# A change to a kernel

A Trainium2 kernel in raw Bass. Each change is traced through the code before it is run; then its result is given, and at the end why.

## The inputs

From the reference program:

~~~python
D_MODEL = 1024
BATCH = 1
SEQ = 256
DEPTH = 2
N_META = 16
A_HEADS = 8
A_HEAD_DIM = 64
KV_LATENT = 128
IDX_HEADS = 8
IDX_DIM = 64
TOPK_MAX = 256
Q_BLOCK = 128
R_HEADS = 4
R_QK_DIM = 64
R_V_DIM = 128
R_CHUNK = 128
ROPE_BASE = 10000.0
N_EXPERTS = 64
N_GROUPS = 8
TOP_GROUPS = 4
TOP_K = 8
D_EXPERT = 256
D_SHARED = 256
ROUTE_SCALE = 2.5
MOE_BLOCK = 128
DN_ALPHA = (2 * DEPTH) ** 0.25
DN_BETA = (8 * DEPTH) ** -0.25
EPS = 1e-6
IN_COLS = (A_HEADS * A_HEAD_DIM, KV_LATENT, IDX_HEADS * IDX_DIM, IDX_DIM, IDX_HEADS,
           R_HEADS * R_QK_DIM, R_HEADS * R_QK_DIM, R_HEADS * R_V_DIM, R_HEADS * R_V_DIM)
D_IN = sum(IN_COLS)
SPLIT_POINTS = tuple(int(v) for v in np.cumsum(IN_COLS)[:-1])
V_COL_START = SPLIT_POINTS[6]
V_COL_END = SPLIT_POINTS[7]
MIX_WIDTH = A_HEADS * A_HEAD_DIM + R_HEADS * R_V_DIM
kernel_name = "hymba_dsa_retnet_deepnorm_moe"
_drawn_inputs = setup_inputs
def setup_inputs(seed: int = 0) -> dict:
    key = jax.random.key(seed)
    ks = jax.random.split(key, 24)
    L = DEPTH
    def nrm(k, shape, scale):
        return jax.random.normal(k, shape, jnp.float32) * scale
    x = nrm(ks[0], (BATCH, SEQ, D_MODEL), 1.0)
    meta_tokens = nrm(ks[1], (N_META, D_MODEL), 1.0)
    w_in = nrm(ks[2], (L, D_MODEL, D_IN), D_MODEL ** -0.5)
    w_in = w_in.at[:, :, V_COL_START:V_COL_END].multiply(DN_BETA)
    w_uk = nrm(ks[3], (L, A_HEADS, A_HEAD_DIM, KV_LATENT), KV_LATENT ** -0.5)
    w_uv = nrm(ks[4], (L, A_HEADS, KV_LATENT, A_HEAD_DIM), KV_LATENT ** -0.5 * DN_BETA)
    kv_norm_w = 1.0 + nrm(ks[5], (L, KV_LATENT), 0.02)
    ret_norm_w = 1.0 + nrm(ks[6], (L, R_HEADS * R_V_DIM), 0.02)
    w_o = nrm(ks[7], (L, MIX_WIDTH, D_MODEL), MIX_WIDTH ** -0.5 * DN_BETA)
    ln1_g = 1.0 + nrm(ks[8], (L, D_MODEL), 0.02)
    ln1_b = nrm(ks[9], (L, D_MODEL), 0.02)
    w_router = nrm(ks[10], (L, D_MODEL, N_EXPERTS), D_MODEL ** -0.5)
    router_bias = nrm(ks[11], (L, N_EXPERTS), 0.01)
    w_gate = nrm(ks[12], (L, N_EXPERTS, D_MODEL, D_EXPERT), D_MODEL ** -0.5)
    w_up = nrm(ks[13], (L, N_EXPERTS, D_MODEL, D_EXPERT), D_MODEL ** -0.5)
    w_down = nrm(ks[14], (L, N_EXPERTS, D_EXPERT, D_MODEL), D_EXPERT ** -0.5 * DN_BETA)
    ws_gate = nrm(ks[15], (L, D_MODEL, D_SHARED), D_MODEL ** -0.5)
    ws_up = nrm(ks[16], (L, D_MODEL, D_SHARED), D_MODEL ** -0.5)
    ws_down = nrm(ks[17], (L, D_SHARED, D_MODEL), D_SHARED ** -0.5 * DN_BETA)
    ln2_g = 1.0 + nrm(ks[18], (L, D_MODEL), 0.02)
    ln2_b = nrm(ks[19], (L, D_MODEL), 0.02)
    return {"x": x, "meta_tokens": meta_tokens, "w_in": w_in, "w_uk": w_uk, "w_uv": w_uv,
            "kv_norm_w": kv_norm_w, "ret_norm_w": ret_norm_w, "w_o": w_o,
            "ln1_g": ln1_g, "ln1_b": ln1_b, "w_router": w_router, "router_bias": router_bias,
            "w_gate": w_gate, "w_up": w_up, "w_down": w_down,
            "ws_gate": ws_gate, "ws_up": ws_up, "ws_down": ws_down,
            "ln2_g": ln2_g, "ln2_b": ln2_b}
def setup_inputs(seed=0):
    import zlib
    import numpy as np
    out = dict(_drawn_inputs(seed))
    spreads = {}
    factors = {'kv_norm_w': 8.0, 'ret_norm_w': 3.068}
    for name, (base, spread) in spreads.items():
        noise = np.random.default_rng([zlib.crc32(name.encode()), seed]).standard_normal(out[name].shape)
        drawn = base * np.exp(spread * noise) if base else spread * noise
        out[name] = __import__('jax').numpy.asarray(drawn.astype(out[name].dtype))
    for name, factor in factors.items():
        out[name] = (out[name] * factor).astype(out[name].dtype)
    return out
~~~

## The kernel

This version passes the check below. Parts that the changes do not touch are left out, as marked.

~~~python
from contextlib import ExitStack
import numpy as np
import concourse.bass as bass
from concourse import mybir
F32 = mybir.dt.float32
I32 = mybir.dt.int32
ALU = mybir.AluOpType
ACT = mybir.ActivationFunctionType
AX = mybir.AxisListType.X
D = 1024
SEQ = 256
DEPTH = 2
META = 16
T = META + SEQ
# ... lines 15 to 17 left out
R_HEADS, R_QK, R_V = 4, 64, 128
E, GROUPS, TOP_GROUPS = 64, 8, 4
F = 256
# ... lines 21 to 23 left out
KC = D // 128
CHUNKS = [(0, 16), (16, 128), (144, 128)]
KEYS = [16, 144, 272]
CAP = 64
EXTRA = 4
ROUNDS = 1 + EXTRA
PAIRS = E // 2
ROW = D + E
# ... lines 32 to 38 left out
QUERIES = [[0, 1, 2], [1, 2]]
FIRST = [0, META]
def tally(rows):
    at, tables = 0, []
# ... lines 43 to 70 left out
NORMS = [(0, 0), (0, 1), (1, 0), (1, 1)]
NORM_ORDER = dict(TURN_ORDER)
NORM_ORDER[(1, 1)] = [1, 2]
NORM = dict(zip(NORMS, tally([NORM_ORDER[i] for i in NORMS])))
NORM_HALF = dict(zip(NORMS[:3], tally([[n for n in NORM_ORDER[i] if n] for i in NORMS[:3]])))
# ... lines 76 to 80 left out
SUM_BANKS = [(4,), (0, 1), (2, 3)]
EXTRA_SUMS = [EXTRA * 5, EXTRA * 9]
SCORED = [3, 5]
SHARED = tally([[1, 2] + ([0] if l == 0 else []) for l in range(DEPTH)])
# ... lines 85 to 95 left out
LATENT = [[(0, [0])] + [(g + 1, list(range(1 + 4 * g, 5 + 4 * g))) for g in range(4)],
# ... lines 97 to 100 left out
N_CONST = sum(n for _, n in CONSTS)
def shape_constants():
    p = np.arange(128)
    c = {"ident": np.eye(128), "ones": np.ones((128, 128)), "alpha": ALPHA * np.eye(128)}
    half = R_QK // 2
# ... lines 106 to 123 left out
def decoder_kernel(nc, a, out):
    ctx = ExitStack()
    with ctx:
        def sb(name, shape, dt=F32):
            return ctx.enter_context(nc.sbuf_tensor(name, shape, dt))
        def sem(name):
            return ctx.enter_context(nc.semaphore(name))
        bank = [ctx.enter_context(nc.psum_tensor(f"bank{i}", [128, 512], F32)) for i in range(8)]
        ring = sb("ring", [128, 6, 4096])
        const = sb("const", [128, N_CONST])
        h_tok = sb("h_tok", [128, 3, D])
        hT = sb("hT", [128, KC, T])
        ln_par = sb("ln_par", [128, 2, D])
# ... lines 137 to 165 left out
        def carve(sizes):
            at, views = 0, {}
# ... lines 168 to 197 left out
        xhat = [region[:, at:at + 3072].rearrange("p (b n) -> p b n", b=3) for at in (9143, 9192)]
        mo = carve([("xg", 2 * ROW), ("xgT", 2 * 1024), ("y", 2 * 1024), ("selg", 2 * T), ("left", T),
# ... lines 200 to 206 left out
        xg = mo["xg"].rearrange("p (b n) -> p b n", b=2)
# ... lines 208 to 220 left out
        k, at = {}, 0
# ... lines 222 to 230 left out
        const_in = sem("const_in")
# ... lines 232 to 238 left out
        ws_down_in = sem("ws_down_in")
        ws_gate_up_in = sem("ws_gate_up_in")
        ln_par_in = sem("ln_par_in")
# ... lines 242 to 295 left out
        xhat_act = sem("xhat_act")
        xhat_dve = sem("xhat_dve")
        h_ready_tok = sem("h_ready_tok")
        hT_turned = sem("hT_turned")
        hT_act = sem("hT_act")
        hT_dve = sem("hT_dve")
# ... lines 302 to 307 stand in the diff
        score_ready = sem("score_ready")
        chosen_ready = sem("chosen_ready")
        gates_ready = sem("gates_ready")
        chosen_turned = sem("chosen_turned")
        left_ready = sem("left_ready")
        list_step = sem("list_step")
# ... lines 314 to 316 left out
        count_ready = sem("count_ready")
        shared_done = sem("shared_done")
        shared_sig = sem("shared_sig")
        hid_ready = sem("hid_ready")
        hid_turned = sem("hid_turned")
        shared_ready = sem("shared_ready")
# ... lines 323 to 328 left out
        scattered = sem("scattered")
# ... lines 330 to 361 left out
        def meta_quads(b, cols, rows=META):
            return [bank[b][32 * q:32 * q + rows, 0:cols] for q in range(4)]
        block = ctx.enter_context(nc.Block())
        @block.sync
        def _(sp):
# ... lines 367 to 369 left out
            def load_key(l):
                for c0, c1, at in KEY_PARTS:
                    src = w_in_v[l:l + 1, :, :, c0:c1].rearrange("l p k n -> (l p) k n")
                    sp.dma_start(in_slot(KEY)[:, :, at:at + c1 - c0], src).then_inc(w_in_in[KEY], 16)
# ... lines 374 to 399 left out
            sp.dma_start(const[:, 0:128], a["consts"][:, 0:128]).then_inc(ident_in, 16)
            sp.dma_start(h_tok[:, 1, :], x_v[:, 0, :]).then_inc(h_in[1], 16)
            load_in(0, V, 0, 4)
            sp.dma_start(h_tok[:, 2, :], x_v[:, 1, :]).then_inc(h_in[2], 16)
            load_in(0, V, 4, KC, v_rest_in)
            sp.dma_start(h_tok[0:META, 0, :], a["meta_tokens"]).then_inc(h_in[0], 16)
# ... lines 406 to 408 left out
            for l in range(DEPTH):
# ... lines 410 to 422 left out
                sp.dma_start(wsd, wsd_v[l:l + 1].rearrange("l p j n -> (l p) j n")).then_inc(ws_down_in, 16)
# ... lines 424 to 431 left out
                if l == 0:
                    sp.dma_start(h_rows[0:META, D:ROW], gates[0:META, 0, :]).then_inc(gates_stored, 16)
# ... lines 434 to 449 left out
                if l + 1 < DEPTH:
                    with sp.Else():
                        def skip_rounds(s):
                            sp.wait_ge(slot_in[s], (l * ROUNDS + 1) * 256)
                            sp.sem_inc(slot_in[s], 256 * EXTRA)
                        load_next_in(l + 1, l * ROUNDS, skip_rounds)
            for n in (1, 2):
                sp.wait_ge(out_ready, n)
                sp.dma_start(out_v[:, n - 1, :], h_tok[:, n, :]).then_inc(out_stored, 16)
            sp.wait_ge(out_stored, 32)
        @block.tensor
        def _(pe):
            ident = k["ident"]
            mm = pe.matmul
            def turn_h(event, n):
                t0, w = CHUNKS[n]
                if event == "start":
                    pe.wait_ge(h_in[n], 16)
                    rows = h_tok[0:w, n, :].rearrange("t (p k) -> t k p", k=KC)
                else:
                    pe.wait_ge(xhat_act, NORM[event][n])
                    if n:
                        pe.wait_ge(xhat_dve, NORM_HALF[event][n])
                    rows = xhat[event[1]][0:w, n, :].rearrange("t (p k) -> t k p", k=KC)
                for half, b in enumerate(TURN_BANKS[event][n]):
                    per = KC if n == 0 else 4
                    for j in range(per):
                        last = pe.transpose(bank[b][:, j * w:(j + 1) * w], rows[:, half * 4 + j, :], ident[0:w, 0:w])
# ... lines 478 to 482 left out
            def turn_lists(g):
                hold_here(pe, list_step, g * (CAP // 4) + CAP // 4)
                own = ident[0:64, 0:64].rearrange("p (q e) -> p e q", e=2)
                for e in range(2):
                    last = mm(bank[7][64 * e:64 * e + 64, 0:PAIRS], mo["list"][0:64, :], own[:, e, :], start=True, stop=True)
                last.then_inc(list_turned, 1)
            def scatter(l, u, n, half, stop=False):
                if n == 0:
                    for q, o in enumerate(meta_quads(SUM_BANKS[0][0], 256)):
                        last = mm(o, selg[:, u, 0:META], y_sb[:, u, q * 256:(q + 1) * 256], start=False, stop=stop,
                                  skip_group_check=True)
                else:
                    t0, w = CHUNKS[n]
# ... lines 496 to 502 stand in the diff
                    rows = xg[:, u, 0:D].rearrange("s (p k) -> s k p", k=KC)
                    for j in range(4):
                        last = pe.transpose(bank[7][:, j * 128:(j + 1) * 128], rows[:, 4 * part + j, :], ident)
                    last.then_inc((xta_done, xtb_done)[part], 1)
# ... lines 507 to 511 left out
                def two_pairs(i, first=False, final=False):
                    for u in range(2):
# ... lines 514 to 533 left out
                            pe.wait_ge(ht_ready, g * 32 + p)
                        if not ends:
                            pe.wait_ge(gathered[1 - u], past * (16 * 16) + ((i + u) * 16 + 16))
                            turn_x(1 - u, 0)
                        if not opens:
# ... lines 539 to 549 stand in the diff
                        for j in range(2):
                            last = pe.transpose(bank[7][:, j * 128:(j + 1) * 128], mo["h"][:, j * 128:(j + 1) * 128], ident)
                        last.then_inc(ht_done, 1)
                        if not opens:
# ... lines 554 to 559 stand in the diff
                        for half in range(2):
                            if not opens or half:
                                pe.wait_ge(y_ready, g * 64 + p * 2 + half)
                            for j in range(2):
                                for e in range(2):
                                    last = mm(bank[6][64 * e:64 * e + 64, :],
                                              mo["h2"][:, j * 128 + 64 * e:j * 128 + 64 * e + 64],
                                              w[:, e, j, half * 512:(half + 1) * 512], start=(j == 0), stop=(j == 1))
# ... lines 568 to 573 stand in the diff
                two_pairs(PAIRS // 2 - 1, final=True)
                pe.reg_add(rounds_run, rounds_run, 1)
            def last_sums(l, r, done, value):
                pe.wait_ge(y_ready, (l * ROUNDS + r) * 64 + 64)
                pe.wait_ge(selg_ready, (l * ROUNDS + r) * 32 + 32)
                for n, half in SUM_ORDER[l]:
                    scatter(l, 1, n, half, stop=True).then_inc(done, 1)
                hold_here(pe, done, value)
                pe.sem_inc(scattered, 1)
# ... lines 583 to 585 left out
            for l in range(DEPTH):
                before = "start" if l == 0 else (l - 1, 1)
                lo = FIRST[l]
# ... lines 589 to 593 left out
                def project_tokens(name, k0=0, k1=KC):
# ... lines 595 to 597 left out
                    for kk in range(k0, k1):
# ... lines 599 to 602 left out
                        else:
                            for q, o in enumerate(meta_quads(b, 128, 32)):
# ... lines 605 to 703 left out
                def out_latent(at, group, members):
                    n, cols = jobs[members[0]][0], 128 * len(members)
                    pe.wait_ge(prob_copied, jb + members[-1] + 1)
                    if at >= 2:
                        pe.wait_ge(olat_ready, LATENT_BASE[l] + at - 1)
# ... lines 709 to 766 left out
                def ret_values(n):
                    t0, w = CHUNKS[n]
                    b = bank[RET_BANK[n]]
                    if n == 0:
                        for h in range(R_HEADS):
                            rows = slice(32 * h, 32 * h + 32)
# ... lines 773 to 820 left out
                for n, half in MIXED[l]:
                    project_out(n, half, range(4, KC)).then_inc(mix_done, 1)
# ... lines 823 to 847 left out
                def turn_hidden(n):
                    t0, w = CHUNKS[n]
                    pe.wait_ge(hid_ready, SHARED[l][n])
# ... lines 851 to 860 left out
                turn_scores(QUERIES[l][:-1], 0)
# ... lines 862 to 869 left out
                pe.wait_ge(const_in, 16)
                pe.wait_ge(chosen_ready, l + 1)
                ch = rows3["chosen"]
                for n in QUERIES[l]:
                    t0, w = CHUNKS[n]
                    pe.transpose(bank[4][0:64, t0:t0 + w], ch[0:w, n, :], ident[0:w, 0:w])
                for n in QUERIES[l]:
                    last = mm(bank[4][:, 448:512], k["ones"][0:CHUNKS[n][1], :], ch[0:CHUNKS[n][1], n, :],
                              start=(n == QUERIES[l][0]), stop=(n == 2))
# ... lines 879 to 882 left out
                def open_sums(n):
                    t0, w = CHUNKS[n]
                    if n == 0:
                        for q, o in enumerate(meta_quads(SUM_BANKS[0][0], 256)):
                            mm(o, k["alpha"][0:w, 0:w], h_tok[0:w, 0, q * 256:(q + 1) * 256], start=True, stop=False,
                               skip_group_check=True)
                    else:
# ... lines 890 to 926 stand in the diff
                        hold_here(pe, ht_ready, (l * ROUNDS + r) * 32)
                        turn_lists(l * ROUNDS + r)
                        round_(l, r)
                        last_sums(l, r, extra_done, EXTRA_SUMS[0] * l + r * len(SUM_ORDER[l]))
                if l + 1 < DEPTH:
                    with pe.Else():
                        for s, per in ((gates_used, 32), (gu_done, 32), (xta_done, 32), (xtb_done, 32), (ht_done, 32),
                                       (y_done, 64), (list_turned, 1)):
                            pe.wait_ge(s, l * (ROUNDS * per) + per)
                            pe.sem_inc(s, EXTRA * per)
                        pe.sem_inc(extra_done, EXTRA_SUMS[l])
                        pe.wait_ge(scattered, l * SCATTERS + 33)
                        pe.sem_inc(scattered, EXTRA * 32)
        @block.scalar
        def _(act):
            def copy(o, i, s):
                act.activation(o, i, ACT.Copy).then_inc(s, 1)
            def rows_to_features(event, n):
# ... lines 945 to 951 left out
                for kk in range(4):
                    last = act.activation(hT[:, kk, t0:t0 + w], b[:, kk * w:(kk + 1) * w], ACT.Identity,
                                          scale=ln_gT[:, ph, l, kk:kk + 1], bias=ln_bT[:, ph, l, kk:kk + 1])
                last.then_inc(hT_act, 1)
            def normalise(l, ph, n):
                act.wait_ge(ln_shift_ready, NORM[(l, ph)][n])
                w = CHUNKS[n][1]
                scale, bias = ln_rstd[0:w, n:n + 1], ln_shift[0:w, n:n + 1]
# ... lines 960 to 967 left out
                last.then_inc(xhat_act, 1)
# ... lines 969 to 982 left out
            def round_(l, r):
                g = l * ROUNDS + r
                def turned(q, u):
                    act.wait_ge(xta_done, g * 32 + q + 1)
                    act.activation(xgT[:, u, 0:4, :], bank[7][:, :].rearrange("p (k s) -> p k s", k=4), ACT.Copy)\
                        .then_inc(xta_ready, 1)
                def two_pairs(i, first=False, final=False):
                    for u in range(2):
                        p = i * 2 + u
                        if not (first and u == 0):
                            act.wait_ge(ha_ready, g * 32 + p)
                        act.wait_ge(gu_done, g * 32 + p + 1)
                        act.activation(mo["sg"], bank[5][:, 0:F], ACT.Sigmoid).then_inc(sig_ready, 1)
                        if not (final and u == 1):
                            turned(p + 1, 1 - u)
                        if not (first and u == 0):
                            act.wait_ge(scattered, l * SCATTERS + r * 32 + p)
                        for half in range(2):
                            act.wait_ge(y_done, g * 64 + p * 2 + half + 1)
                            act.activation(y_sb[:, u, half * 512:(half + 1) * 512], bank[6][:, :], ACT.Copy)\
                                .then_inc(y_ready, 1)
                turned(0, 0)
                two_pairs(0, first=True)
                with act.Fori(1, PAIRS // 2 - 1) as i:
                    two_pairs(i)
                two_pairs(PAIRS // 2 - 1, final=True)
            rows_to_features("start", 1)
            rows_to_features("start", 2)
            for l in range(DEPTH):
# ... lines 1012 to 1037 left out
                if l:
                    act.wait_ge(h_ready_tok, NORM[(l - 1, 1)][0])
# ... lines 1040 to 1063 left out
                def probs(m):
                    n, h = jobs[m]
                    at = next(j for j, (_, members) in enumerate(LATENT[l]) if m in members)
                    group, members = LATENT[l][at]
                    act.wait_ge(prob_turned, jb + m + 1)
                    if at >= 2 and m == members[0]:
                        act.wait_ge(olat_done, LATENT_BASE[l] + at - 1)
# ... lines 1071 to 1074 left out
                    else:
                        act.activation(pT[:, group % 2, 1:n + 1, c:c + 128],
                                       b[:, 128:(n + 1) * 128].rearrange("p (j q) -> p j q", j=n),
                                       ACT.Copy).then_inc(prob_copied, 1)
# ... lines 1079 to 1081 left out
                for m in range(len(jobs) + 3):
# ... lines 1083 to 1087 left out
                    if 1 <= m <= len(jobs):
                        x = job_probs(m - 1)
                        act.wait_ge(inv_ready, jb + m)
                        act.activation(x, x, ACT.Copy, scale=row_inv[:, m - 1:m]).then_inc(prob_ready, 1)
# ... lines 1092 to 1095 left out
                for j, n in enumerate((1, 2, 0)):
# ... lines 1097 to 1116 left out
                    act.wait_ge(ret_turned, RET[l][n])
                    turned = bank[RET_BANK[n]][:, 0:512 if n else 128].rearrange("p (c t) -> p c t", c=4)
                    copy(qkT[:, :, t0:t0 + w], turned[:, :, 0:w], ret_mix)
                def router_rows(t0, t1, part):
                    act.wait_ge(router_sums, l * 2 + part + 1)
# ... lines 1122 to 1128 stand in the diff
                layer_norm(l, 0, lambda: router_rows(lo, 144, 0))
# ... lines 1130 to 1135 stand in the diff
                    w = CHUNKS[n][1]
                    if n:
                        act.activation(hidden[n], bank[7 - n][:, 0:F], ACT.Sigmoid).then_inc(shared_sig, 1)
                    else:
                        for q in range(2):
                            last = act.activation(hidden[0][0:w, q * 128:(q + 1) * 128], bank[7][32 * q:32 * q + w, 256:384], ACT.Sigmoid)
                        last.then_inc(shared_sig, 1)
                def hidden_features(n):
                    t0, w = CHUNKS[n]
                    act.wait_ge(hid_turned, SHARED[l][n])
                    b, c0 = (bank[7 - n], 0) if n else (bank[7], 384)
                    copy(hsT[:, :, t0:t0 + w], b[:, c0:c0 + 2 * w].rearrange("p (j t) -> p j t", j=2), shared_ready)
# ... lines 1148 to 1151 left out
                for n in SHARED[l]:
                    hidden_features(n)
                hold_here(act, count_ready, l + 1)
                most = act.value_load(count_i[0:1, 0:1], min_val=0, max_val=T)
                round_(l, 0)
                with act.If(most > CAP):
                    with act.Fori(1, ROUNDS) as r:
                        round_(l, r)
                if l + 1 < DEPTH:
                    with act.Else():
                        for s, per in ((sig_ready, 32), (xta_ready, 32), (y_ready, 64)):
                            act.wait_ge(s, l * (ROUNDS * per) + per)
# ... lines 1164 to 1166 left out
        def _(dve):
            steps = [0]
            def step(ins):
                steps[0] += 1
                ins.then_inc(dve_step, 1)
            def after_steps():
                dve.wait_ge(dve_step, steps[0])
# ... lines 1174 to 1196 left out
            def part_stats(l, ph, n, half):
                w = CHUNKS[n][1]
                dve.wait_ge(mix_done if ph == 0 else sums_done, (MIXED if ph == 0 else SUMMED)[l][(n, half)])
# ... lines 1200 to 1219 left out
            def close_stats(l, ph, n):
                w = CHUNKS[n][1]
                parts = 4 if n == 0 and ph == 1 else 2
                after_steps()
                step(dve.bn_aggr(ln_mv[0:w, n, :], ln_stats[0:w, n, 0:parts, :].rearrange("p a b -> p (a b)")))
                after_steps()
                dve.tensor_scalar(ln_var[0:w, n:n + 1], ln_mv[0:w, n, 1:2], EPS, None, ALU.add).then_inc(ln_var_ready, 1)
            def stats(l, ph, n):
                for half in range(2 if n else 1):
                    part_stats(l, ph, n, half)
                close_stats(l, ph, n)
            def shift(l, ph, n):
                w = CHUNKS[n][1]
                dve.wait_ge(ln_rstd_ready, NORM[(l, ph)][n])
                dve.tensor_scalar(ln_shift[0:w, n:n + 1], ln_mv[0:w, n, 0:1], ln_rstd[0:w, n:n + 1], -1.0, ALU.mult, ALU.mult)\
                    .then_inc(ln_shift_ready, 1)
            def normalise(l, ph, n):
                src = h_tok[:, n, 512:D] if ph == 0 else bank[SUM_BANKS[n][1]][:, :]
                dve.tensor_scalar(xhat[ph][:, n, 512:D], src, ln_mv[:, n, 0:1], ln_rstd[:, n:n + 1], ALU.subtract, ALU.mult)\
                    .then_inc(xhat_dve, 1)
            def finish(l, ph, n):
                w = CHUNKS[n][1]
                dve.wait_ge(ln_par_in, (2 * l + ph + 1) * 32)
                dve.wait_ge(xhat_act, NORM[(l, ph)][n])
                if n:
                    dve.wait_ge(xhat_dve, NORM_HALF[(l, ph)][n])
                step(dve.tensor_tensor(h_tok[0:w, n, :], xhat[ph][0:w, n, :], ln_par[0:w, 0, :], ALU.mult))
                after_steps()
                dve.tensor_tensor(h_tok[0:w, n, :], h_tok[0:w, n, :], ln_par[0:w, 1, :], ALU.add).then_inc(h_ready_tok, 1)
            def mixer_norm(l):
                if l == 0:
                    stats(l, 0, 0)
                    shift(l, 0, 0)
                stats(l, 0, 1)
                if l == 0:
# ... lines 1255 to 1269 stand in the diff
                shift(l, 1, 1)
                normalise(l, 1, 1)
                part_stats(l, 1, 2, 1)
                close_stats(l, 1, 2)
# ... lines 1274 to 1280 left out
                for n in (1, 2, 0):
                    finish(l, 1, n)
            def last_norm(l):
                def centre(n):
                    dve.wait_ge(ln_par_in, (2 * l + 2) * 32)
                    for half, b in enumerate(SUM_BANKS[n]):
                        cols = slice(half * 512, (half + 1) * 512)
                        step(dve.scalar_tensor_tensor(xhat[1][:, n, cols], bank[b][:, :], ln_mv[:, n, 0:1], ln_par[:, 0, cols],
                                                      ALU.subtract, ALU.mult))
                def scale(n):
                    dve.wait_ge(ln_rstd_ready, NORM[(l, 1)][n])
                    after_steps()
                    dve.scalar_tensor_tensor(h_tok[:, n, :], xhat[1][:, n, :], ln_rstd[:, n:n + 1], ln_par[:, 1, :],
                                             ALU.mult, ALU.add).then_inc(out_ready, 1)
# ... lines 1295 to 1297 left out
                scale(1)
                centre(2)
                scale(2)
            def make_lists(l, g, j0=0, j1=CAP // 8):
                left = mo["left"][0:64, FIRST[l]:T]
                for j in range(j0, j1):
                    eight = mo["list"][0:64, 8 * j:8 * j + 8]
                    dve.max(eight, left).then_inc(list_step, 1)
# ... lines 1306 to 1311 stand in the diff
                dve.tensor_scalar(mo["idf"], bank[7][:, 0:PAIRS], -1.0, None, ALU.mult).then_inc(idf_ready, 1)
                dve.wait_ge(idf_ready, g + 1)
            def round_(l, r, extra, shared_hidden=None):
                g = l * ROUNDS + r
                lo = FIRST[l]
                def turned(q, u):
                    dve.wait_ge(xtb_done, g * 32 + q + 1)
                    dve.tensor_copy(xgT[:, u, 4:8, :], bank[7][:, :].rearrange("p (k s) -> p k s", k=4)).then_inc(xtb_ready, 1)
                def read_gate(q, u):
                    dve.scalar_tensor_tensor(mo["gpair"], xg[:, u, bass.ds(D + q * 2, 2)], 1.0, k["half"], ALU.mult, ALU.mult,
                                             accum_out=mo["gsel"][:, u:u + 1]).then_inc(gate_read, 1)
                if extra:
                    hold_here(dve, gather_over, g)
# ... lines 1325 to 1331 stand in the diff
                    for u in range(2):
                        p = i * 2 + u
                        dve.wait_ge(gate_read, g * 32 + p + 1)
                        dve.wait_ge(scattered, l * SCATTERS + r * 32 + p)
                        dve.tensor_scalar(selg[:, u, lo:T], k["iota_t"][:, lo:T], mo["idf"][:, bass.ds(p, 1)],
                                          mo["gsel"][:, u:u + 1], ALU.is_equal, ALU.mult).then_inc(selg_ready, 1)
                        dve.wait_ge(sig_ready, g * 32 + p + 1)
                        dve.tensor_tensor(mo["ha"], mo["sg"], bank[5][:, 0:F], ALU.mult).then_inc(ha_ready, 1)
                        dve.wait_ge(gu_done, g * 32 + p + 1)
                        dve.wait_ge(ht_done, g * 32 + p)
                        dve.wait_ge(ha_ready, g * 32 + p + 1)
                        dve.tensor_tensor(mo["h"], mo["ha"], bank[5][:, F:2 * F], ALU.mult).then_inc(h_ready, 1)
                        if not (final and u == 1):
                            turned(p + 1, 1 - u)
                            read_gate(p + 1, 1 - u)
                        dve.wait_ge(ht_done, g * 32 + p + 1)
                        dve.tensor_copy(mo["h2"], bank[7][:, 0:F]).then_inc(ht_ready, 1)
                with dve.Fori(0, PAIRS // 2 - 1) as i:
                    two_pairs(i)
                two_pairs(PAIRS // 2 - 1, final=True)
            step(dve.memset(ssq[:], 1.0))
            step(dve.memset(ret_mv[:], 1.0))
            after_steps()
            for n in (1, 2, 0):
                rows_to_features("start", n)
            for l in range(DEPTH):
                lo = FIRST[l]
# ... lines 1359 to 1363 left out
                dve.tensor_scalar(wi[:, 1:3, :], bank[6][:, 72:216].rearrange("p (c n) -> p c n", c=2)[:, :, 64:72],
                                  I_HEADS ** -0.5, None, ALU.mult).then_inc(wi_ready, 1)
# ... lines 1366 to 1369 left out
                dve.tensor_scalar(ckv_var[:, :], ssq[:, :], 1.0 / LAT, EPS, ALU.mult, ALU.add).then_inc(ckv_var_ready, 1)
# ... lines 1371 to 1373 left out
                for n, (t0, w) in enumerate(CHUNKS):
                    dve.scalar_tensor_tensor(ckv[0:w, n, :], bank[7][0:w, n * 128:(n + 1) * 128], ckv_rstd[0:w, n:n + 1],
                                             kvn_w[0:w, :], ALU.mult, ALU.mult).then_inc(ckv_ready, 1)
# ... lines 1377 to 1379 left out
                def choose(n, first):
                    K = KEYS[n]
                    wk = work[:, 0:K]
                    for h in range(I_HEADS):
# ... lines 1384 to 1386 left out
                        dve.scalar_tensor_tensor(wk, rl[:, m % 2, 0:K], wi[:, n, h:h + 1], causal[n] if h == 0 else wk,
                                                 ALU.mult, ALU.add).then_inc(index_added, 1)
# ... lines 1389 to 1398 left out
                dve.wait_ge(const_in, 16)
# ... lines 1400 to 1404 left out
                for m in range(len(jobs) + 4):
# ... lines 1406 to 1420 left out
                    for at, (group, members) in enumerate(LATENT[l]):
                        if members[-1] == m - 4:
                            n = jobs[members[0]][0]
                            dve.wait_ge(olat_done, LATENT_BASE[l] + at + 1)
# ... lines 1425 to 1453 left out
                def ret_gate(n):
# ... lines 1455 to 1461 left out
                    dve.tensor_tensor(o, o, g_, ALU.mult).then_inc(ret_ready, 1)
# ... lines 1463 to 1476 left out
                dve.wait_ge(score_ready, SCORED[l])
# ... lines 1478 to 1501 left out
                step(dve.tensor_tensor(cubes["biased"], cubes["biased"], part["rank"].unsqueeze(3).to_broadcast([128, nq, 8, 8]),
                                       ALU.add))
                after_steps()
                for n in QUERIES[l]:
                    step(dve.max(best8[:, :], s3["biased"][:, n, :]))
                    after_steps()
                    step(dve.match_replace(s3["picked"][:, n, :], best8[:, :], s3["biased"][:, n, :], TAKEN))
                    after_steps()
                dve.tensor_scalar(part["chosen"], part["picked"], -2e38, None, ALU.is_le).then_inc(chosen_ready, 1)
                dve.wait_ge(chosen_ready, l + 1)
                step(dve.tensor_tensor(part["tmp"], part["score"], part["chosen"], ALU.mult))
                after_steps()
                gsum, ginv = mo["gsum"][:, own_chunks], mo["ginv"][:, own_chunks]
                step(dve.tensor_reduce(gsum, part["tmp"], AX, ALU.add))
                after_steps()
                step(dve.reciprocal(ginv, gsum))
                after_steps()
                dve.scalar_tensor_tensor(gates[:, own_chunks, :], part["tmp"], ROUTE_SCALE,
                                         ginv.unsqueeze(2).to_broadcast([128, nq, E]), ALU.mult, ALU.mult)\
                    .then_inc(gates_ready, 1)
                def shared_hidden(n):
                    dve.wait_ge(shared_sig, SHARED[l][n])
                    w = CHUNKS[n][1]
                    if n:
                        parts = [(hidden[n], bank[7 - n][:, 0:F], bank[7 - n][:, F:2 * F])]
                    else:
                        parts = [(hidden[0][0:w, q * 128:(q + 1) * 128], bank[7][32 * q:32 * q + w, 256:384],
                                  bank[7][32 * (q + 2):32 * (q + 2) + w, 256:384]) for q in range(2)]
                    for o, g, _ in parts:
                        step(dve.tensor_tensor(o, o, g, ALU.mult))
                    after_steps()
# ... lines 1533 to 1552 stand in the diff
                    hold_here(dve, extra_done, EXTRA_SUMS[l])
                if l + 1 < DEPTH:
                    with dve.Else():
                        for s, per in ((selg_ready, 32), (gate_read, 32), (ha_ready, 32), (h_ready, 32), (xtb_ready, 32),
                                       (ht_ready, 32), (list_step, CAP // 4), (ids_ready, 1), (idf_ready, 1)):
                            dve.wait_ge(s, l * (ROUNDS * per) + per)
# ... lines 1559 to 1563 left out
        def _(pool):
            steps = [0]
            def step(ins):
                steps[0] += 1
                ins.then_inc(pool_step, 1)
            def after_steps():
                pool.wait_ge(pool_step, steps[0])
# ... lines 1571 to 1573 left out
            after_steps()
# ... lines 1575 to 1582 left out
            def load_ln(l, g_, b_):
                for j, src in enumerate((a[g_], a[b_])):
                    pool.dma_start(ln_par[:, j, :], src[l:l + 1, :].partition_broadcast(128)).then_inc(ln_par_in, 16)
            def layer_norm(l, ph):
                for n in NORM_ORDER[(l, ph)]:
                    w = CHUNKS[n][1]
# ... lines 1589 to 1594 stand in the diff
                for q in range(PAIRS):
                    u = q % 2
                    if q >= 2:
                        hold_here(pool, xtb_done, g * 32 + q - 1)
                        hold_here(pool, gate_read, g * 32 + q - 1)
                    pool.indirect_dma_start(out=xg[:, u, :], out_offset=None, in_=h_rows,
                                            in_offset=bass.IndirectOffsetOnAxis(ap=rank_i[:, q:q + 1], axis=0),
                                            bounds_check=T - 1, oob_is_err=False).then_inc(gathered[u], 16)
                    if q == 3 and between:
                        between()
                pool.wait_ge(gathered[1], pool.snap(rounds_run) * (16 * 16) + 16 * 16)
                pool.sem_inc(gather_over, 1)
                pool.reg_add(rounds_run, rounds_run, 1)
            pool.wait_ge(v_rest_in, 16)
            pool.dma_start(const[:, 128:N_CONST], a["consts"][:, 128:N_CONST]).then_inc(const_in, 16)
            load_mix(0)
            for ph, (g_, b_) in enumerate((("ln1_g", "ln1_b"), ("ln2_g", "ln2_b"))):
# ... lines 1612 to 1617 left out
            for l in range(DEPTH):
# ... lines 1619 to 1621 left out
                pool.wait_ge(const_in, 16)
                for j, n in enumerate((1, 2, 0)):
# ... lines 1624 to 1630 left out
                    for s in range(2):
                        step(pool.tensor_tensor(xa[:, :, s, :], x[:, :, s, :], cs, ALU.mult))
                        step(pool.tensor_tensor(xb[:, :, s, :], x[:, :, 1 - s, :], sn, ALU.mult))
                    after_steps()
                    step(pool.tensor_tensor(x[:, :, 0, :], xa[:, :, 0, :], xb[:, :, 0, :], ALU.subtract))
                    pool.tensor_tensor(x[:, :, 1, :], xa[:, :, 1, :], xb[:, :, 1, :], ALU.add).then_inc(rot_ready, 1)
                    pool.wait_ge(rot_ready, l * 3 + j + 1)
                    after_steps()
                pool.wait_ge(small_mix, l * 64 + 64)
                pool.wait_ge(retn_w0_in, 16)
                for n in RET_ORDER[l]:
                    w, cols, weight = (CHUNKS[n][1], 4 * R_V, retn_w) if n else (128, R_V, retn_w0)
                    pool.wait_ge(gate_sig, RET[l][n])
                    pool.tensor_tensor(gate[0:w, n, 0:cols], gate[0:w, n, 0:cols], sg_tmp[0:w, 0:cols], ALU.mult).then_inc(gate_mul, 1)
                    pool.wait_ge(gate_mul, RET[l][n])
                    pool.tensor_tensor(gate[0:w, n, 0:cols], gate[0:w, n, 0:cols], weight[0:w, :], ALU.mult).then_inc(gate_ready, 1)
                    pool.wait_ge(ret_var_ready, RET[l][n])
# ... lines 1648 to 1661 stand in the diff
                    load_mix(l + 1)
                    load_moe(l + 1)
                round_(l, 0, load_next if l + 1 < DEPTH else None)
                hold_here(pool, count_ready, l + 1)
                most = pool.value_load(count_i[0:1, 0:1], min_val=0, max_val=T)
                with pool.If(most > CAP):
                    with pool.Fori(1, ROUNDS) as r:
                        round_(l, r)
# ... lines 1670 to 1673 left out
                if l + 1 < DEPTH:
                    pool.wait_ge(h_ready_tok, NORM[(l, 1)][0])
# ... lines 1676 to 1695 left out
~~~

## The check

Each version is built for the chip and then run in the instruction-level simulator with its race detector on. The run must end, and the outputs must be finite and agree with the reference within bounds. A version can fail by a data race, a semaphore race, a deadlock, NaN or inf, wrong values, a read of memory that it has not written, or a refusal by the build. The simulator fills memory that was never written with NaN and refuses most reads of bytes that still belong to an earlier tile.

## Change 1, to the kernel above

~~~diff
--- before.py
+++ after.py
@@ -302,6 +302,7 @@
         h_stored = sem("h_stored")
         gates_stored = sem("gates_stored")
         moe_clear = sem("moe_clear")
+        rows_clear = sem("rows_clear")
         router_sums = sem("router_sums")
         router_copied = sem("router_copied")
         router_done = sem("router_done")
@@ -496,7 +497,7 @@
                     last = mm(bank[SUM_BANKS[n][half]][0:w, :], selg[:, u, t0:t0 + w], y_sb[:, u, half * 512:(half + 1) * 512],
                               start=False, stop=stop, skip_group_check=True)
                 return last
-            def round_(l, r):
+            def round_(l, r, shared_piece=None):
                 g = l * ROUNDS + r
                 past = pe.snap(rounds_run)
                 def turn_x(u, part):
@@ -539,11 +540,15 @@
                             pe.wait_ge(y_ready, g * 64 + p * 2)
                             pe.wait_ge(selg_ready, g * 32 + p)
                             scatter(l, 1 - u, 1, 0)
+                        elif shared_piece:
+                            shared_piece(0)
                         if not ends:
                             pe.wait_ge(xta_ready, g * 32 + p + 2)
                             turn_x(1 - u, 1)
                         if not opens:
                             scatter(l, 1 - u, 1, 1)
+                        elif shared_piece:
+                            shared_piece(1)
                         pe.wait_ge(h_ready, g * 32 + p + 1)
                         if not ends:
                             pe.wait_ge(xtb_ready, g * 32 + p + 2)
@@ -554,6 +559,8 @@
                             scatter(l, 1 - u, 2, 0)
                             if l == 0:
                                 scatter(l, 1 - u, 0, 0)
+                        elif shared_piece:
+                            shared_piece(2)
                         pe.wait_ge(ht_ready, g * 32 + p + 1)
                         pe.wait_ge(slot_in[base + 2], arrived)
                         w = ring[:, base + 2, :].rearrange("p (e j n) -> p e j n", e=2, j=2)
@@ -568,6 +575,8 @@
                             last.then_inc(y_done, 1)
                             if half == 0 and not opens:
                                 scatter(l, 1 - u, 2, 1).then_inc(scattered, 1)
+                            elif half == 0 and shared_piece:
+                                shared_piece(3).then_inc(scattered, 1)
                 two_pairs(0, first=True)
                 with pe.Fori(1, PAIRS // 2 - 1) as i:
                     two_pairs(i)
@@ -890,37 +899,42 @@
                         for half, b in enumerate(SUM_BANKS[n]):
                             mm(bank[b][:, :], k["alpha"], h_tok[:, n, half * 512:(half + 1) * 512], start=True, stop=False,
                                skip_group_check=True)
-                def shared_down(n):
+                def shared_down(n, pieces):
                     t0, w = CHUNKS[n]
                     pe.wait_ge(shared_ready, SHARED[l][n])
-                    if n == 0:
-                        parts = [(o, q * 256, 256) for q, o in enumerate(meta_quads(SUM_BANKS[0][0], 256))]
-                    else:
-                        parts = [(bank[b][0:w, :], half * 512, 512) for half, b in enumerate(SUM_BANKS[n])]
-                    for j in range(2):
+                    for at in pieces:
+                        if n == 0:
+                            j, parts = at, [(o, q * 256, 256) for q, o in enumerate(meta_quads(SUM_BANKS[0][0], 256))]
+                        else:
+                            j, half = at // 2, at % 2
+                            parts = [(bank[SUM_BANKS[n][half]][0:w, :], half * 512, 512)]
                         for o, c0, cols in parts:
                             last = mm(o, hsT[:, j, t0:t0 + w], wsd[:, j, c0:c0 + cols], start=False, stop=False,
                                       skip_group_check=True)
                     return last
+                pe.wait_ge(score_ready, SCORED[l])
+                if l == 0:
+                    pe.wait_ge(shared_sig, SHARED[l][0])
+                turn_lists(l * ROUNDS)
                 pe.wait_ge(h_ready_tok, NORM[(l, 0)][2])
-                pe.wait_ge(ws_down_in, l * 16 + 16)
                 open_sums(1)
                 turn_hidden(1)
                 open_sums(2)
                 turn_hidden(2)
-                shared_down(1)
-                pe.wait_ge(score_ready, SCORED[l])
-                turn_lists(l * ROUNDS)
+                pe.wait_ge(ws_down_in, l * 16 + 16)
+                shared_down(1, range(4))
                 if l == 0:
                     turn_hidden(0)
                     open_sums(0)
-                last = shared_down(2)
-                if l == 0:
-                    last = shared_down(0)
-                last.then_inc(scattered, 1)
                 hold_here(pe, count_ready, l + 1)
                 most = pe.value_load(count_i[0:1, 0:1], min_val=0, max_val=T)
-                round_(l, 0)
+                pe.wait_ge(shared_ready, SHARED[l][QUERIES[l][0] if l == 0 else 2])
+                def shared_piece(at):
+                    last = shared_down(2, [at])
+                    if l == 0 and at >= 2:
+                        last = shared_down(0, [at - 2])
+                    return last
+                round_(l, 0, shared_piece)
                 last_sums(l, 0, sums_done, SUMMED[l][SUM_ORDER[l][-1]])
                 with pe.If(most > CAP):
                     with pe.Fori(1, ROUNDS) as r:
@@ -1122,7 +1136,7 @@
                     copy(mo["logitT"][0:E, t0:t1], bank[4][0:E, t0:t1], router_copied)
                 def scores(ns, part):
                     act.wait_ge(router_done, l * 2 + part + 1)
-                    act.wait_ge(moe_clear, l * 2 + 2)
+                    act.wait_ge(moe_clear, l + 1)
                     for n in ns:
                         w = CHUNKS[n][1]
                         act.activation(rows3["score"][0:w, n, :], bank[7][0:w, n * E:(n + 1) * E], ACT.Sigmoid).then_inc(score_ready, 1)
@@ -1130,6 +1144,8 @@
                 scores(QUERIES[l][:-1], 0)
                 router_rows(144, T, 1)
                 scores([2], 1)
+                act.wait_ge(const_in, 16)
+                act.activation(mo["xg"], const[:, 0:2 * ROW], ACT.Copy, scale=0.0).then_inc(rows_clear, 1)
                 def shared_gate(n):
                     act.wait_ge(h_ready_tok, NORM[(l, 0)][1])
                     act.wait_ge(shared_done, SHARED[l][n])
@@ -1255,15 +1271,11 @@
                     rows_to_features((l, 0), 0)
                 shift(l, 0, 1)
                 normalise(l, 0, 1)
-                if l == 0:
-                    finish(l, 0, 0)
                 stats(l, 0, 2)
                 rows_to_features((l, 0), 1)
                 shift(l, 0, 2)
                 normalise(l, 0, 2)
                 rows_to_features((l, 0), 2)
-                finish(l, 0, 1)
-                finish(l, 0, 2)
             def expert_norm(l):
                 stats(l, 1, 1)
                 part_stats(l, 1, 2, 0)
@@ -1306,6 +1318,14 @@
                     hold_here(dve, list_step, g * (CAP // 4) + 2 * j + 1)
                     dve.match_replace(left, eight, left, 0.0).then_inc(list_step, 1)
                     hold_here(dve, list_step, g * (CAP // 4) + 2 * j + 2)
+            def first_lists(l):
+                left, at = mo["left"][0:64, FIRST[l]:T], l * ROUNDS * (CAP // 4)
+                for j in range(CAP // 8):
+                    eight = mo["list"][0:64, 8 * j:8 * j + 8]
+                    dve.max(eight, left).then_inc(list_step, 1)
+                    dve.wait_ge(list_step, at + 2 * j + 1)
+                    dve.match_replace(left, eight, left, 0.0).then_inc(list_step, 1)
+                    dve.wait_ge(list_step, at + 2 * j + 2)
             def read_lists(g):
                 dve.wait_ge(list_turned, g + 1)
                 dve.tensor_scalar(rank_i[:, :], bank[7][:, 0:PAIRS], -1.0, FAR, ALU.mult, ALU.add).then_inc(ids_ready, 1)
@@ -1325,7 +1345,8 @@
                     make_lists(l, g)
                 read_lists(g)
                 if shared_hidden:
-                    shared_hidden(0)
+                    for n in SHARED[l]:
+                        shared_hidden(n)
                 turned(0, 0)
                 read_gate(0, 0)
                 def two_pairs(i, final=False):
@@ -1533,20 +1554,17 @@
                     for o, _, u in parts:
                         last = dve.tensor_tensor(o, o, u, ALU.mult)
                     last.then_inc(hid_ready, 1)
-                shared_hidden(1)
                 dve.wait_ge(chosen_turned, l + 1)
                 dve.scalar_tensor_tensor(mo["left"][0:64, lo:T], bank[4][0:64, lo:T], -1.0, k["iota_t"][0:64, lo:T],
                                          ALU.mult, ALU.mult).then_inc(left_ready, 1)
+                dve.wait_ge(left_ready, l + 1)
+                first_lists(l)
                 step(dve.tensor_reduce(mo["cmax"][0:1, :], bank[4][0:1, 448:512], AX, ALU.max))
                 after_steps()
                 dve.tensor_copy(count_i[0:1, :], mo["cmax"][0:1, :]).then_inc(count_ready, 1)
-                dve.wait_ge(left_ready, l + 1)
-                make_lists(l, l * ROUNDS, 0, 5)
-                shared_hidden(2)
-                make_lists(l, l * ROUNDS, 5)
                 hold_here(dve, count_ready, l + 1)
                 most = dve.value_load(count_i[0:1, 0:1], min_val=0, max_val=T)
-                round_(l, 0, False, shared_hidden if l == 0 else None)
+                round_(l, 0, False, shared_hidden)
                 with dve.If(most > CAP):
                     with dve.Fori(1, ROUNDS) as r:
                         round_(l, r, True)
@@ -1589,6 +1607,15 @@
                     pool.wait_ge(ln_var_ready, NORM[(l, ph)][n])
                     pool.tensor_tensor(ln_rstd[0:w, n:n + 1], ln_var[0:w, n:n + 1], half_pow[0:w, 0:1], ALU.pow)\
                         .then_inc(ln_rstd_ready, 1)
+            def finish(l, n):
+                rows = slice(0, CHUNKS[n][1])
+                pool.wait_ge(ln_par_in, (2 * l + 1) * 32)
+                pool.wait_ge(xhat_act, NORM[(l, 0)][n])
+                if n:
+                    pool.wait_ge(xhat_dve, NORM_HALF[(l, 0)][n])
+                step(pool.tensor_tensor(h_tok[rows, n, :], xhat[0][rows, n, :], ln_par[rows, 0, :], ALU.mult))
+                after_steps()
+                pool.tensor_tensor(h_tok[rows, n, :], h_tok[rows, n, :], ln_par[rows, 1, :], ALU.add).then_inc(h_ready_tok, 1)
             def round_(l, r, between=None):
                 g = l * ROUNDS + r
                 hold_here(pool, ids_ready, g + 1)
@@ -1648,14 +1675,15 @@
                     pool.tensor_tensor(ret_rstd[:, 4 * n:4 * n + 4], ret_var[:, 4 * n:4 * n + 4], half_pow[:, 0:4], ALU.pow)\
                         .then_inc(ret_rstd_ready, 1)
                 layer_norm(l, 0)
+                for n in QUERIES[l]:
+                    finish(l, n)
                 pool.memset(mo["score"], 0.5).then_inc(moe_clear, 1)
-                pool.memset(xg[:, :, :], 0.0).then_inc(moe_clear, 1)
                 for n in QUERIES[l]:
                     t0, w = CHUNKS[n]
                     pool.wait_ge(h_ready_tok, NORM[(l, 0)][n])
                     pool.dma_start(h_rows[t0:t0 + w, 0:D], h_tok[0:w, n, :]).then_inc(h_stored, 16)
                 load_ln(l, "ln2_g", "ln2_b")
-                pool.wait_ge(moe_clear, l * 2 + 2)
+                pool.wait_ge(rows_clear, l + 1)
                 pool.wait_ge(h_stored, (48, 80)[l])
                 pool.wait_ge(gates_stored, (32, 48)[l])
                 def load_next():
~~~

### Trace

1. Hunks in order.
- New semaphore `rows_clear`.
- PE `round_` takes `shared_piece`; pieces 0 to 3 run on the opening pair (banks 2, 3, 4), and piece 3 carries the `scattered` increment.
- PE `shared_down` is split into pieces. `turn_lists` (bank 7) moves ahead of the `h_ready_tok` wait, with a new `shared_sig` wait in layer 0. A `shared_ready` wait precedes `round_`.
- ACT `scores` waits `moe_clear >= l + 1`; ACT zeroes `mo["xg"]` and raises `rows_clear`.
- DVE loses the three `finish(l, 0, n)` calls, gains `first_lists`, and runs every `shared_hidden(n)` after `read_lists`. The count moves behind the lists.
- Pool gains `finish`, placed before the `mo["score"]` memset; it loses the `xg` memset and waits `rows_clear`.

2. Where does `finish` now stand in the Pool stream? In program order:
`layer_norm(l, 0)`, then `for n in QUERIES[l]: finish(l, n)`, then `pool.memset(mo["score"], 0.5).then_inc(moe_clear, 1)`.
For l = 0, `QUERIES[0] = [0, 1, 2]`. `finish(0, 2)` holds the Pool sequencer at `xhat_act >= NORM[(0,0)][2]` and `xhat_dve >= NORM_HALF[(0,0)][2]`. `moe_clear` reaches 1 only after both, so it now depends on ACT and DVE normalising chunk 2.

3. Does ACT wait on `moe_clear` before it normalises chunk 2? The ACT order is `layer_norm(l, 0, lambda: router_rows(lo, 144, 0))`, `scores(..., 0)`, `router_rows(144, T, 1)`, `scores([2], 1)`. The wait `act.wait_ge(moe_clear, l + 1)` sits in `scores`, after `layer_norm` returns. The callback inside `layer_norm` is `router_rows`, which waits only `router_sums`. The body of ACT `layer_norm` is left out (lines 969 to 982). With `normalise(0,0,2)` inside it, `xhat_act` is raised before the `moe_clear` wait. DVE `normalise(l, 0, 2)` follows `shift(l, 0, 2)`, which needs `ln_rstd_ready` from Pool's `layer_norm`, already issued before `finish`. No cycle arises on this edge. Count: one increment per layer, 1 then 2, equal to `l + 1`.

4. Can PE reach the moved `turn_lists`? It waits `score_ready >= SCORED[0] = 3` (ACT, step 3), `shared_sig >= SHARED[0][0]`, and `list_step >= 16`. `SHARED` tallies `[1, 2, 0]` then `[1, 2]`, so the value is 3 (4 and 5 in layer 1). `shared_gate(n)` on ACT needs `h_ready_tok >= NORM[(0,0)][1]` (Pool) and `shared_done` (PE, earlier in its stream, lines 862 to 869 left out). The three `shared_gate` calls against the `hidden_features` loop: lines 1148 to 1151 are left out, and the printed loop comes after them. `list_step` comes from `first_lists`, which needs `chosen_turned`, raised by PE before. DVE issues 8 × 2 = 16 increments from `at = 0`; in layer 1 `at = 5 × 16 = 80`, and `turn_lists(5)` waits 96. The waits can be met.

5. Bank 7 in layer 0: is the PE write ordered against chunk 0's shared data? `turn_lists` writes `bank[7][64e:64e+64, 0:32]`, all four quadrants. ACT's sigmoid reads of `bank[7][32q:32q+w, 256:384]` are closed by `shared_sig >= 3`. DVE's `shared_hidden(0)` reads columns 256:384 after `read_lists` has waited `list_turned`. `start=True` clears bits and leaves data, as the Trainium skill, "PSUM — Partial Sum Buffer", states, so columns 256:384 survive. DVE `shared_hidden(1)` reads bank 6 and `shared_hidden(2)` bank 5 (`bank[7 - n]`), neither touched by `turn_lists`. In layer 1 there is no chunk 0, and `score_ready >= 5` covers ACT's reads of bank 7.

6. Later bank 7 users. `turn_hidden(0)` waits `hid_ready >= 3`, raised after `read_lists` and all of `shared_hidden(0)` in DVE order. ACT reads columns 384 onward after `hid_turned`. PE then waits `shared_ready >= SHARED[0][0] = 3` (layer 1: `SHARED[1][2] = 5`) before `round_`, so `turn_x` into bank 7 and the gate-up into bank 5 follow ACT's last `hidden_features` read. In layer 1, `hid_ready >= 5` puts `read_lists` before `turn_x`. These accesses are ordered.

7. The ACT write of `mo["xg"]`. `carve` starts at `at = 0` and `xg` is first, 2 × 1088 = 2176 floats. `xhat[0]` is `region[:, 9143:12215]`. If both lie in `region`, columns 0:2176 miss it. The write follows `scores([2], 1)`, hence `moe_clear`, so it comes no earlier in the layer than the mixer's end. Source: `const[:, 0:2176]` after `const_in >= 16`; columns 0:128 arrive under `ident_in`, waited by PE long before and inherited through `router_done`. `N_CONST` is summed over `CONSTS`, which is on left-out lines; finite constants times 0.0 give 0. Pool waits `rows_clear >= l + 1` before any gather. The previous layer's readers of `xg` precede through `sums_done` and the norm chain.

8. Does the moved `finish` read `xhat[0]` while expert buffers are written? In the old code DVE finished all three chunks inside `mixer_norm`, before any routing write on DVE. Now the readers are on Pool, and the score memset follows them in Pool order. `after_steps()` inside `finish(0, 2)` completes the last `xhat[0]` read before the memset issues. ACT score writes wait `moe_clear`, and DVE routing waits `score_ready`. One ACT write does not wait: `router_rows(lo, 144, 0)` copies into `mo["logitT"][0:64, 0:144]` after `router_sums` alone. In the old code that write could also come before `finish(l,0,1)` and `finish(l,0,2)`, but after `finish(0,0,0)` through `rows_to_features((l,0),1)`. `router_rows(144, T, 1)` follows `scores`, hence `moe_clear`. The offset of `logitT` is on left-out lines 200 to 206. The printed entries end at 2176 + 2048 + 2048 + 544 + 272 = 7088, below 9143, so an overlap with chunk 0's columns 9143:10167 cannot be formed from the printed text.

9. `h_tok` write after read. `finish` overwrites `h_tok[rows, n]` after `xhat_act` and `xhat_dve`, the same two waits the DVE version carried, which cover both normalise reads. `h_ready_tok` increments come in order 0, 1, 2 as before (layer 1: 1, 2). Each is separated by `after_steps()`, though that waits on the next mult and not the previous add. "GPSIMD Engine Reference" in the Trainium skill says each core takes instructions in turn and completion joins all eight, so the increments stay in order. All operands are fp32 SBUF from partition 0, legal on Pool. `ln_par_in >= 32` is a load issued earlier on lines left out; `load_ln(ln2)` follows the `h_ready_tok` waits.

10. Pieces and `scattered`. Piece `at` uses `j = at // 2`, `half = at % 2`: banks 2, 3, 2, 3, all four products. Layer 0 adds chunk 0 with j = 0, 1 into bank 4 at pieces 2 and 3, after `open_sums(0)`. Matmuls end in program order, so piece 3's increment covers all. `scattered` still gains one before the pair increments: `33` stands. DVE at p = 0 waits `l * SCATTERS`, at p = 1 waits `+ 1`, now raised during pair 0 before PE needs `selg_ready`. PE pair 0 needs `h_ready` and `ht_ready` of p = 0 only, so no cycle. Extra rounds pass no piece. `open_sums(0)` writes bank 4 after `hid_ready >= 3`, which follows DVE's `tensor_reduce` of bank 4. `hsT` and `wsd` are now read during pair 0, with piece 3 between the two `y` halves; the ACT write of `y_sb` half 0 overlaps it in time, harmful only if `hsT` or `wsd` aliases `y`, and that layout is left out.

11. Weighing. No printed line gives a cycle, a miscount or an unordered pair. The remaining risk is a race from aliasing on unseen offsets (`hsT`, `wsd`, `logitT`). The riskiest new access is the bank 7 write in the moved `turn_lists`, closed by `pe.wait_ge(shared_sig, SHARED[l][0])` and `list_turned`. The version is expected to pass.

Verdict before the run: it passes the check (chance of passing: 62 in 100).

### Result

The version passed the check. It also gave the right result on a Trainium2 chip.

## Why change 1 passed

A near version failed with a data race:

~~~text
PsumBankConflict: PSUM bank conflict (core 0): PE WRITE(bank7) and the earlier Activation READ(bank7) both use PSUM bank 7, partitions 0-31, and nothing orders them: the earlier instruction is Activation instruction #151 and engine PE is only synchronized with Activation instructions through #147.
Prior Instruction I-4238 : ACT Activation wait:S[shared_done]>=3 out=[dt.float32@region_set+10167:[[15232, 16], [1, 128]]] in=[dt.float32@bank7_set+256:[[512, 16], [1, 128]], 0, 1, 0] func=ActivationFunctionType.Sigmoid 
[cut]
~~~

From that version to this one:

~~~diff
--- before.py
+++ after.py
@@ -914,7 +914,8 @@
                     return last
                 pe.wait_ge(score_ready, SCORED[l])
+                if l == 0:
+                    pe.wait_ge(shared_sig, SHARED[l][0])
                 turn_lists(l * ROUNDS)
                 pe.wait_ge(h_ready_tok, NORM[(l, 0)][2])
-                pe.wait_ge(count_ready, l + 1)
                 open_sums(1)
                 turn_hidden(1)
~~~

The place most open to breaking is `turn_lists(l * ROUNDS)`, moved ahead of `pe.wait_ge(h_ready_tok, NORM[(l, 0)][2])` and `turn_hidden`. Its matmuls write `bank[7][64 * e:64 * e + 64, 0:PAIRS]`, all four quadrants. In layer 0, ScalarE's `shared_gate(0)` reads `bank[7][32 * q:32 * q + w, 256:384]`. The columns are disjoint, but the Trainium skill, "PSUM — Partial Sum Buffer", states that two engines on one bank and quadrant collide whichever columns they touch. `score_ready >= SCORED[0]` (3) covers only the score reads, which come earlier in ScalarE's stream. The line `pe.wait_ge(shared_sig, SHARED[l][0])` (3) closes the pair, since the last chunk 0 sigmoid raises it. VectorE's reads of those columns follow `list_turned` in `read_lists`.

The near version lacks that wait. Its message names a PE write against I-4238, a Sigmoid waiting `shared_done >= 3` and reading bank 7 from column 256 on 16 partitions: the `q = 0` read. The printed message does not name the PE instruction, but the code fixes it as the `turn_lists` matmul for `e = 0`: it is the first PE write to partitions 0 to 31 of bank 7 after the `score_ready` wait, and the later ones (`turn_hidden(0)`, `round_`) follow `hid_ready >= 3`, which VectorE raises after `shared_sig >= 3`. The near version on a chip: not run.

The dropped `count_ready` wait was redundant: `turn_hidden(1)` waits `hid_ready`, which VectorE raises after its bank 4 `tensor_reduce`, ahead of `open_sums(0)`.

The trace in hindsight. Step 5 decided it, naming the bank 7 pair and the `shared_sig` wait that the near version lacks. Step 10's "`h_ready` and `ht_ready` of p = 0 only" is short: before piece 3, PE pair 0 also waits `xta_ready` and `xtb_ready` at `g * 32 + 2`. ScalarE and VectorE raise both in their own p = 0 pass, ahead of their `scattered` waits at p = 1, so the conclusion stands. The figures 16, 80, 96, 2176 and 7088 recount.

Steps 3, 4, 7, 8, 9 and 10 rested on left-out lines: the ACT `layer_norm` body, the PE `shared` calls, the `shared_gate` calls, `CONSTS`, the offsets of `logitT`, `hsT` and `wsd`, and the `ln_par_in` load. The pass settles those doubts for the check: no cycle, no aliasing race reported. The message puts the chunk 0 sigmoid's output at `region` offset 10167, just past chunk 0 of `xhat[0]` (9143 + 1024), an overlay the trace did not examine.

To carry over. When a TensorE write to a PSUM bank is moved earlier, list every ScalarE and VectorE access to that bank and quadrant, disjoint columns included, that was ordered only by the waits it has now passed. Find for each what orders it now, such as a semaphore raised by that access itself or by a later compute instruction of the same engine; a bare nop or `sem_inc`, with no wait or drain of that engine covering the access before it, does not serve.
